# A change to a kernel

A Trainium2 kernel in Tile. Each change is traced through the code before it is run; then its result is given, and at the end why.

## The inputs

From the reference program:

~~~python
D_MODEL = 1024
BATCH = 1
SEQ = 256
DEPTH = 2
GRID_W = 64
CTX_LEN = 256
N_Q_HEADS = 8
N_KV_HEADS = 2
HEAD_DIM = 64
ATTN_WIDTH = N_Q_HEADS * HEAD_DIM
KV_WIDTH = N_KV_HEADS * HEAD_DIM
Q_BLOCK = 128
ROPE_THETA = 10000.0
POOL_WINDOWS = (2, 4, 8, 16)
N_POOL_GROUPS = 4
POOL_GROUP_DIM = 128
POOL_WIDTH = N_POOL_GROUPS * POOL_GROUP_DIM
MIX_IN_WIDTH = ATTN_WIDTH + 2 * KV_WIDTH + POOL_WIDTH
MIX_OUT_WIDTH = ATTN_WIDTH + POOL_WIDTH
CONV_WIDTH = D_MODEL
CONV_K = 3
N_EXPERTS = 16
EXPERT_FF = 1024
CAPACITY_FACTOR = 2
NORM_EPS = 1e-6
DEEPNORM_ALPHA = (2 * DEPTH) ** 0.25
DEEPNORM_BETA = (8 * DEPTH) ** -0.25
H_A = 8
NOPE = 64
ROPE_D = 32
V_A = 64
Q_LORA = 256
KV_LORA = 128
W_A = H_A * V_A
H_B = 8
HD_B = 64
W_B = H_B * HD_B
H_C = 8
HD_C = 64
W_C = H_C * HD_C
DECAY_LORA = 64
AAA_LORA = 64
MV_LORA = 32
SHIFT_COLS = 3 * W_C + DECAY_LORA + AAA_LORA
RWKV_DECAY_SCALE = 0.606531
GN_EPS = 64e-5
EPS = 1e-6
NEG_INF = -1e30
IN_COLS = sum(IN_SIZES)
def setup_inputs(seed=0):
    out = dict(first_inputs(seed))
    for name, value in second_inputs(seed + 1).items():
        if name != "x":
            out[name + "_2"] = value
    return out
def setup_inputs(seed=0):
    import zlib
    import numpy as np
    out = dict(_drawn_inputs(seed))
    spreads = {}
    factors = {'ctx': 8.0,
     'c_ctx': 3.175,
     'b_mod': 5.926,
     'q_norm_g': 8.0,
     'k_norm_g': 8.0,
     'pool_scale': 8.0,
     'mla_qa_g_2': 8.0,
     'mla_kva_g_2': 8.0,
     'mla_q_g_2': 8.0,
     'mla_knope_g_2': 8.0,
     'mla_krope_g_2': 8.0,
     'fox_q_g_2': 8.0,
     'fox_k_g_2': 8.0,
     'rwkv_k_k_2': 4.613,
     'rwkv_lnx_g_2': 6.202,
     'rwkv_lnx_b_2': 6.457}
    for name, (base, spread) in spreads.items():
        noise = np.random.default_rng([zlib.crc32(name.encode()), seed]).standard_normal(out[name].shape)
        drawn = base * np.exp(spread * noise) if base else spread * noise
        out[name] = __import__('jax').numpy.asarray(drawn.astype(out[name].dtype))
    for name, factor in factors.items():
        out[name] = (out[name] * factor).astype(out[name].dtype)
    return out
~~~

## The kernel

This version passes the check below. Parts that the changes do not touch are left out, as marked.

~~~python
import math
from contextlib import ExitStack
import numpy as np
import concourse.bass as bass
import concourse.tile as tile
from concourse import mybir
F32 = mybir.dt.float32
BF16 = mybir.dt.bfloat16
F32R = mybir.dt.float32r
U8 = mybir.dt.uint8
U32 = mybir.dt.uint32
AF = mybir.ActivationFunctionType
ALU = mybir.AluOpType
AX = mybir.AxisListType
PSUM = bass.MemoryType.PSUM
# ... lines 16 to 25 left out
def _col_list(i):
# ... lines 27 to 33 left out
    for l in range(2):
        for n in ("norm_g", "mla_qa_g", "mla_kva_g", "rwkv_mu", "rwkv_w0", "rwkv_a0",
                  "rwkv_k_k", "rwkv_k_a", "rwkv_r_k", "rwkv_lnx_g", "rwkv_lnx_b"):
            out.append((f"{n}{l}", _cols(i[n + "_2"][l])))
        for n in ("fox_q_g", "fox_k_g"):
            out.append((f"{n}{l}", _cols(np.tile(i[n + "_2"][l], 2))))
        bf = np.zeros((128, 1), np.float32)
        bf[32:40, 0] = i["fox_b_f_2"][l]
        out.append((f"fox_b_f{l}", bf))
    out.append(("rwkv_v0", _cols(i["rwkv_v0_2"][0])))
# ... lines 44 to 68 left out
def _consts():
    c = {}
    P = np.arange(128)
    ident = np.eye(128, dtype=np.float32)
    ones = np.ones((128, 128), np.float32)
    bones = (P[:, None] // 64 == P[None] // 64).astype(np.float32)
    selq = np.zeros((128, 4, 128), np.float32)
    for q in range(4):
        selq[32 * q, q] = 1.0
    selq = selq.reshape(128, 512)
    iota = np.broadcast_to(np.arange(256, dtype=np.float32), (128, 256))
    tokid = np.stack([P, P + 128], 1).astype(np.float32)
    m16 = (P[:, None] // 16 == P[None] // 16)
# ... lines 82 to 88 stand in the diff
        hsel[:64, j, 2 * j] = 1.0
# ... lines 90 to 96 stand in the diff
    inv = (np.float32(10000.0) ** (-np.arange(0, 32, 2, dtype=np.float32) / np.float32(32))).astype(np.float32)
    ang = np.concatenate([row[:, None] * inv, col[:, None] * inv], -1).astype(np.float32)
    cs, sn = np.cos(ang).astype(np.float32), np.sin(ang).astype(np.float32)
    cosi = np.repeat(cs, 2, axis=1)
    sini = np.stack([-sn, sn], -1).reshape(256, 64)
    lay = lambda t: t.reshape(2, 128, -1).transpose(1, 0, 2).reshape(128, -1)
    f1 += [("cosi", lay(cosi)), ("sini", lay(sini))]
    ang2 = (np.arange(256, dtype=np.float32)[:, None] * inv[None]).astype(np.float32)
    f2 += [("cos2", lay(np.cos(ang2).astype(np.float32))), ("sin2", lay(np.sin(ang2).astype(np.float32)))]
    c["cf"], c["cf1"], c["cf2"] = f, f1, f2
    t = np.arange(256)
    band = np.zeros((4, 256, 256), np.float32)
    for g, w in enumerate(POOL_WINDOWS):
        lo = np.maximum(t - w // 2, 0)
        hi = np.minimum(t + w // 2, 256)
        m = ((t[:, None] >= lo[None]) & (t[:, None] < hi[None])).astype(np.float32)
        band[g] = m / (hi - lo).astype(np.float32)[None] - np.eye(256, dtype=np.float32)
    c["band"] = np.ascontiguousarray(band.reshape(4, 2, 128, 256).transpose(2, 0, 1, 3).reshape(128, 2048))
    st = (P[:, None] < P[None]).astype(np.float32)
    inc = (P[:, None] <= P[None]).astype(np.float32)
# ... lines 117 to 119 left out
def _cat(n):
    return np.ascontiguousarray(np.concatenate([x for _, x in _C[n]], 1))
# ... lines 122 to 124 left out
def _prep(i):
# ... lines 126 to 129 left out
    a["ctxT"] = np.ascontiguousarray(i["ctx"][0].T)
# ... lines 131 to 136 left out
    a["pr"] = np.ascontiguousarray(np.broadcast_to(np.concatenate([rep[n] for n in sorted(_REPW)]), (128, _NREP)))
# ... lines 138 to 151 left out
class _K:
    def __init__(s, ctx, tc, I, out, dbg=None):
# ... lines 154 to 160 stand in the diff
        s.n += 1
        return f"{p}_{s.n}"
    def const(s, shape, dt=F32, name="k"):
        n = s.nm(name)
        return s.kp.tile(shape, dt, name=n, tag=n)
    def cload(s, n):
        w = sum(a.shape[1] for _, a in _C[n])
        t = s.const([128, w], name=n)
        s.nc.scalar.dma_start(t, s.I[n])
        o = 0
        for m, a in _C[n]:
# ... lines 172 to 185 stand in the diff
        s.nc.tensor.transpose(out, in_, s.ident)
    def tr2(s, out, in_, n):
        s.nc.tensor.transpose(out, in_, s.ident[:n, :n])
    def copy(s, out, in_, eng=None):
        if eng is None:
            s.flip ^= 1
            eng = "a" if s.flip else "v"
        if eng == "a":
            s.nc.scalar.copy(out, in_)
        elif eng == "v":
            s.nc.vector.tensor_copy(out, in_)
        else:
            s.nc.gpsimd.tensor_copy(out, in_)
    def aff(s, out, in_, sc, bi, eng=None):
        if eng is None:
# ... lines 201 to 211 left out
    def D(s, name, ap):
        if s.dbg is not None and name in s.dbg:
            s.nc.gpsimd.dma_start(s.dbg[name], ap)
    def col(s, n, a=0, b=None):
        o = _COLO[n]
        w = _COLW[n]
        return s.pc[:, o + a:o + (w if b is None else b)]
    def setup(s):
        nc, I = s.nc, s.I
        s.pc = s.const([128, _NCOL], name="pc")
        nc.scalar.dma_start(s.pc, I["pc"])
        s.cload("cf")
        s.prt = s.const([128, _NREP], name="prt")
        nc.scalar.dma_start(s.prt, I["pr"])
        s.mh = s.const([128, 1], name="mh")
# ... lines 227 to 229 left out
    def slot(s, name="wt"):
        return s.ring.tile([128, s.rw], F32, name=s.nm(name), tag="ring")
    def load_cols(s, src, c0, c1, name="wt"):
# ... lines 233 to 237 left out
    def load_rows(s, src, name="wt"):
# ... lines 239 to 253 left out
    def modcols(s, l, j, name):
# ... lines 255 to 260 left out
        for c in range(2 if l == 0 and j < 2 else 1):
            src = pt[:, :256].rearrange("p (i q r) -> p q i r", i=2, q=4)[:, :, :, 16 * c]
# ... lines 263 to 294 left out
        for tt in range(2):
# ... lines 296 to 302 left out
        for tt in range(2):
# ... lines 304 to 308 left out
        for (tt, hf), p in Y.items():
# ... lines 310 to 327 left out
    def fold(s, g, b, scale, shift):
        A = s.tiny(8, "fA")
        Bc = s.tiny(8, "fB")
        s.nc.vector.tensor_tensor(A, g, scale, op=ALU.mult)
# ... lines 332 to 345 left out
        for tt in range(2):
# ... lines 347 to 349 left out
    def block1(s):
        nc, I = s.nc, s.I
# ... lines 352 to 362 left out
        cT = s.w(8, "cT").rearrange("p (k t) -> p k t", k=8)
# ... lines 364 to 377 left out
        for l in range(2):
# ... lines 379 to 388 left out
            A, Bc = s.fold(s.col(f"ln_mix_g{l}"), s.col(f"ln_mix_b{l}"), m[l, 4][:, 0, :], m[l, 3][:, 0, :])
# ... lines 390 to 406 left out
    def qkrope(s, out, src, nh, g, rot):
        nc = s.nc
        sv = src.rearrange("p (h d) -> p h d", d=64)
        sq = s.w(2, "sq")[:, :nh * 64]
# ... lines 411 to 434 left out
    def mixer0(s, uT, ucT, m):
        nc, I = s.nc, s.I
# ... lines 437 to 466 left out
        for tt in range(2):
# ... lines 468 to 476 left out
        wp = s.load_cols(wi, 768, 1280)
        pn = s.w(4, "pn").rearrange("p (t d) -> p t d", t=2)
        for tt in range(2):
# ... lines 480 to 504 left out
        for j in range(4):
            PT = [s.w(4, "PT").rearrange("p (k t) -> p k t", k=4) for _ in range(2)]
            for tt in range(2):
                sp = [s.A("s") for _ in range(2)]
                P = [s.w(2, "P") for _ in range(2)]
# ... lines 510 to 525 left out
            po = s.B("po")
            for k in range(4):
                for g in range(2):
                    s.mm(po[64 * g:64 * g + 64, :256], V[:, k, 64 * g:64 * g + 64], PT[g][:, k, :], k == 0, k == 3,
                         tile_position=(0, 64 * g))
# ... lines 531 to 533 left out
        for tt in range(2):
# ... lines 535 to 541 left out
    def mixer1(s, xhat, m):
        nc, I = s.nc, s.I
        A, Bc = s.fold(s.col("ln_ffn_g0"), s.col("ln_ffn_b0"), m[1, 1][:, 0, :], m[1, 0][:, 0, :])
# ... lines 545 to 549 left out
        for hf in range(2):
            w = [s.load_cols(wc, 1024 * i + 512 * hf, 1024 * i + 512 * hf + 512) for i in (1, 2, 0)]
            for f4 in range(4):
                f = 4 * hf + f4
                pc = s.A("cv")
                pb = s.B("cvb")
# ... lines 556 to 579 left out
    def moe(s, l, xhat, A, Bc):
        nc, I = s.nc, s.I
# ... lines 582 to 586 left out
        for tt in range(2):
# ... lines 588 to 602 left out
        for tt in range(2):
# ... lines 604 to 622 left out
        for tt in range(2):
# ... lines 624 to 642 left out
        for e in range(16):
            ph = []
            for W in (I["w_exp_gate"], I["w_exp_up"]):
                p = s.B("gu")[:, :256]
                for hf in range(2):
                    w = s.load_rows(W[l, e, 512 * hf:512 * hf + 512, :])
                    for k in range(4):
                        for q in range(4):
                            s.mm(p[32 * q:32 * q + 32], xe2[hf][:, k, 32 * e:32 * e + 32],
                                 w[:, k, 256 * q:256 * q + 256], hf == 0 and k == 0, hf == 1 and k == 3,
                                 tile_position=(0, 32 * q))
                ph.append(p)
            sg = s.w(1, "sg")
            nc.scalar.activation(sg, ph[0], AF.Silu)
            nc.vector.tensor_tensor(sg, sg, ph[1], op=ALU.mult)
            pt = s.B("ht")
            for i in range(2):
                s.tr(pt[:, 128 * i:128 * i + 128], sg[:, 128 * i:128 * i + 128])
            hT = s.w(1, "hT").rearrange("p (i q c) -> p i q c", i=2, q=4)
            s.copy(hT.rearrange("p i q c -> p (i q c)"), pt[:, :256], "v")
            C = s.w(1, "C")
            nc.vector.tensor_scalar(C, s.iota, ig[:, e:e + 1], ig[:, 16 + e:17 + e], ALU.is_equal, ALU.mult)
            py = s.B("ye")[:, :256]
            for hf in range(2):
                w = s.load_rows(I["w_exp_down"][l, e, 512 * hf:512 * hf + 512, :])
                for k in range(4):
                    kt = 4 * hf + k
                    for q in range(4):
                        s.mm(py[32 * q:32 * q + 32], hT[:, kt % 2, kt // 2, :], w[:, k, 256 * q:256 * q + 256],
                             kt == 0, kt == 7, tile_position=(0, 32 * q))
            ye = s.w(1, "ye")
            s.copy(ye, py, "a")
            for tt in range(2):
                for q in range(4):
                    s.mm(F[q][:, 256 * tt:256 * tt + 256], C[32 * q:32 * q + 32, 128 * tt:128 * tt + 128],
                         ye[32 * q:32 * q + 32, :], e == 0 and tt == 0, e == 15, tile_position=(32 * q, 0),
                         skip_group_check=True)
        if s.dbg is not None and f"f{l}" in s.dbg:
            ft = s.w(8, "fdbg").rearrange("p (t d) -> p t d", t=2)
            for q in range(4):
                s.copy(ft[:, :, 256 * q:256 * q + 256], F[q].rearrange("p (t d) -> p t d", t=2))
            s.D(f"f{l}", ft)
        return s.y_moe(F), h
    def setup2(s):
        nc = s.nc
        s.imask = s.const([128, 512], U8, name="imask")
        imf = s.w(2, "imf")
        nc.scalar.dma_start(imf, s.I["imask"])
# ... lines 691 to 696 stand in the diff
        for l in range(2):
            t = s.const([128, 32], name="hb")
            for i, n in enumerate(("rwkv_w0", "rwkv_a0", "rwkv_v0")):
                if n == "rwkv_v0":
                    if l == 0:
                        continue
                    src = s.col(n)
                else:
                    src = s.col(f"{n}{l}")
                nc.vector.tensor_scalar_mul(t[:, 4 * i:4 * i + 4], src, 0.5)
            nc.vector.tensor_scalar(t[:, 12:16], s.col(f"rwkv_k_a{l}"), -1.0, 1.0, ALU.mult, ALU.add)
            nc.vector.tensor_scalar(t[:, 16:29], s.col(f"rwkv_mu{l}"), -1.0, 1.0, ALU.mult, ALU.add)
            s.hb.append(t)
# ... lines 710 to 720 stand in the diff
        hi = s.wp.tile([128, 1024], F32R, name=s.nm("wh"), tag="wh", bufs=s.wb["sp"])
        lo = s.wp.tile([128, 1024], F32R, name=s.nm("wl"), tag="wl", bufs=s.wb["sp"])
        hi = hi.rearrange("p (k n) -> p k n", n=n)
        lo = lo.rearrange("p (k n) -> p k n", n=n)
        s.split(src, hi, lo)
        return hi, lo
    def mm3(s, out, w, x, c0=0):
        wh, wl = w
# ... lines 729 to 735 left out
    def pairs(s, win, c0, n, hn):
        for c in range(0, n, 256):
            raw = s.load_cols(win, c0 + c, c0 + c + 256)
            p = s.A("pj")
            for i in range(2):
                s.mm3(p[:, 256 * i:256 * i + 256], s.split_w(raw[:, :, 128 * i:128 * i + 128]), hn)
# ... lines 742 to 748 stand in the diff
            t = s.w(1, "sxt")
            i = idx + j
            nc.gpsimd.tensor_scalar(t, b[:, j, 0:256], s.col(f"rwkv_mu{l}", i, i + 1), 1.0, ALU.mult, ALU.mult)
            nc.vector.scalar_tensor_tensor(out[:, j, :], b[:, j, 1:257], s.hb[l][:, 16 + i:17 + i], t,
                                           op0=ALU.mult, op1=ALU.add)
    def gate_T(s, win, c0, hn):
# ... lines 755 to 761 stand in the diff
        return u
    def o_parts(s):
        return [s.wp.tile([128, 4, 256], F32R, name=s.nm(n), tag=n, bufs=1) for n in ("oh", "ol")]
    def attn(s, prep, qT, kT, v, aug, scale, u):
        nc = s.nc
        oh, ol = s.o_parts()
        for g in range(2):
            po = s.B("po").rearrange("p (j t) -> p j t", j=2)
            for par in range(2):
                hs = [4 * g + par, 4 * g + par + 2]
                ppt = [s.B("ppt") for _ in range(2)]
                for h in hs:
                    if prep is not None:
                        prep(h)
                for tt in range(2):
                    n = 128 * (tt + 1)
                    sp = s.B("sp").rearrange("p (i k) -> p i k", i=2)
                    for i, h in enumerate(hs):
                        o = sp[:, i, :n]
                        s.mm(o, qT(h, tt), kT(h, n), True, False)
                        if aug is not None:
                            s.mm(o, *aug(h, tt, n), False, False)
                        s.mm(o[:, n - 128:n], s.identb, s.maskb, False, True)
                    mx = s.tiny(2, "mx")
                    sm = s.tiny(2, "sm")
                    P = s.wp.tile([128, 2, 256], F32, name=s.nm("P"), tag="P", bufs=2)
                    nc.vector.tensor_reduce(mx, sp[:, :, :n], axis=AX.X, op=ALU.max)
                    nc.vector.tensor_scalar_mul(mx, mx, -float(scale))
                    for i in range(2):
                        nc.scalar.activation(P[:, i, :n], sp[:, i, :n], AF.Exp, bias=mx[:, i:i + 1],
                                             scale=float(scale), accum_out=sm[:, i:i + 1])
                    nc.vector.reciprocal(sm, sm)
                    for i in range(2):
                        nc.gpsimd.tensor_scalar(P[:, i, :n], P[:, i, :n], sm[:, i:i + 1], 0.5, ALU.mult, ALU.mult)
                        if tt == 0:
                            s.tr(ppt[i][:, 0:128], P[:, i, 0:128])
                        else:
                            s.tr(ppt[i][:, 128:256], P[:, i, 0:128])
                            s.tr(ppt[i][:, 256:384], P[:, i, 128:256])
                for i, h in enumerate(hs):
                    PT = s.wp.tile([128, 384], F32, name=s.nm("PT"), tag="PT", bufs=2)
                    s.copy(PT, ppt[i][:, :384])
# ... lines 804 to 810 stand in the diff
    def merge(s, l, win, hn, b, o, mg):
# ... lines 812 to 818 stand in the diff
                raw = s.slot("wp").rearrange("p (k n) -> p k n", k=4)
                nc.sync.dma_start(raw, W[:, 512 * (q // 2):512 * (q // 2) + 512].rearrange("(k p) n -> p k n", p=128))
            w = s.split_w(raw[:, :, 256 * (q % 2):256 * (q % 2) + 256])
            p2 = s.A("pp")
# ... lines 823 to 830 left out
    def block2(s):
        nc, I = s.nc, s.I
        x = s.x2T
        s.nsp = 0
        for l in range(2):
            win = I["w_in_2"][l]
            pss = s.B("ss")
            sqs = []
            for k in range(8):
                sq = s.w(1, "sq")
                nc.scalar.activation(sq, x[:, k, :], AF.Square)
                sqs.append(sq)
            for tt in range(2):
                for k in range(8):
                    s.mm(pss[:, tt:tt + 1], sqs[k][:, 128 * tt:128 * tt + 128], s.ones[:, 0:1], k == 0, k == 7)
            r2 = s.tiny(2, "r2")
            s.rstd(r2, pss[:, 0:2], 2, 1 / 1024, EPS)
            dg = s.w(1, "dg").rearrange("p (t u) -> p t u", t=2)
            rs = s.B("rs")[:, :256]
            for tt in range(2):
                nc.vector.tensor_scalar_mul(dg[:, tt, :], s.ident, r2[:, tt:tt + 1])
                s.mm(rs[:, 128 * tt:128 * tt + 128], s.ones, dg[:, tt, :], True, True)
# ... lines 853 to 870 left out
            s.merge(l, win, hn, 0, oa, mg)
# ... lines 872 to 878 stand in the diff
            s.merge(l, win, hn, 2, oc, mg)
# ... lines 880 to 884 left out
            for q, p in s.pairs(I["w_out_2"][l], 0, 1024, (mh, mlo)):
                xv = x[:, 2 * q:2 * q + 2, :].rearrange("p j t -> p (j t)")
                nc.vector.tensor_tensor(xv, xv, p, op=ALU.add)
                if l == 1:
                    for tt in range(2):
                        po = s.B("xo")[:, :256]
                        for i in range(2):
                            s.tr(po[:, 128 * i:128 * i + 128], x[:, 2 * q + i, 128 * tt:128 * tt + 128])
                        o = s.w(1, "o")
                        s.copy(o, po)
                        nc.sync.dma_start(s.out[128 * tt:128 * tt + 128, 256 * q:256 * q + 256], o)
            s.D(f"xo{l}T", x)
    def rwkv_front(s, l, win, hn):
        nc, I = s.nc, s.I
        hb = s.hb[l]
        f = lambda t: t.rearrange("p j t -> p (j t)")
        wup = s.w(2, "wup")
        nc.scalar.dma_start(wup[0:64], I["rwkv_w_up_2"][l])
        nc.scalar.dma_start(wup[64:128], I["rwkv_a_up_2"][l])
        sl = s.slot("wl").rearrange("p (k n) -> p k n", k=8)
        nc.gpsimd.memset(sl[:, :, 168:256], 0.0)
        for a, b, c in ((0, 4520, 128), (128, 384, 32), (160, 2464, 8)):
            nc.sync.dma_start(sl[:, :, a:a + c], win[:, b:b + c].rearrange("(k p) n -> p k n", p=128))
        p = s.A("pl")
# ... lines 909 to 914 left out
        s.copy(kf, p[0:64, 256:512], "v")
        if l == 0:
            v = s.vf = s.const([128, 4, 256], name="vf")
# ... lines 918 to 921 left out
        if l == 1:
# ... lines 923 to 930 left out
            s.copy(vs, p, "v")
            for jj in range(2):
# ... lines 933 to 942 left out
                nc.vector.tensor_tensor(d, f(s.vf[:, 2 * jj:2 * jj + 2, :]), vv, op=ALU.subtract)
# ... lines 944 to 961 left out
        for jj in range(2):
            r, k, th, a, En, kk, sq, km = [fr[:, i, :] for i in range(8)]
            j2 = lambda t: t.rearrange("p (j t) -> p j t", j=2)
            _, p = next(rp)
            s.shiftmix(l, 2 * jj, p, j2(r))
            _, p = next(kp)
# ... lines 968 to 977 left out
            Lb = s.wp.tile([128, 4, 129], F32, name=s.nm("Lb"), tag="Lb", bufs=1)
# ... lines 979 to 997 left out
            nc.scalar.activation(sq, kk, AF.Square)
            p = s.B("pn")
            for c in range(2):
                for i in range(2):
                    j = 2 * jj + i
                    s.mm(p[:, 4 * c:4 * c + 4], sq[:, 256 * i + 128 * c:256 * i + 128 * c + 128],
                         s.hsel[:, 8 * j + 4 * jj:8 * j + 4 * jj + 4], i == 0, i == 1)
            iv = s.tiny(8, "iv")
# ... lines 1006 to 1008 left out
            for c in range(2):
# ... lines 1010 to 1012 left out
                for i in range(2):
                    s.tr(pi[:, 256 * i + 128 * c:256 * i + 128 * c + 128], ivb[:, 128 * i:128 * i + 128])
            nc.vector.tensor_tensor(kk, kk, pi, op=ALU.mult)
            for i in range(2):
                j = 2 * jj + i
                o = slice(256 * i, 256 * i + 256)
# ... lines 1019 to 1022 left out
            q = slice(4 * jj, 4 * jj + 4)
# ... lines 1024 to 1028 left out
            for i in range(2):
                j = 2 * jj + i
                o = slice(256 * i, 256 * i + 256)
                nc.vector.scalar_tensor_tensor(km[:, o], km[:, o], s.col(f"rwkv_r_k{l}", j, j + 1), r[:, o],
                                               op0=ALU.mult, op1=ALU.mult)
                s.mm(p[:, o], s.bones, km[:, o], True, True)
            nc.vector.tensor_tensor(f(bv[:, 2 * jj:2 * jj + 2, :]), p, f(v[:, 2 * jj:2 * jj + 2, :]), op=ALU.mult)
        return dict(kf=kf, KR=KR, BK=BK, bv=bv, vN=vN, sc=sc)
    def rwkv_core(s, l, R):
        nc = s.nc
        KR, BK, bv, vN, sc = R["KR"], R["BK"], R["bv"], R["vN"], R["sc"]
        yT = bv
# ... lines 1041 to 1060 stand in the diff
                s.mm(p[:, 256:512], BK[b0:b0 + 64, jc, 1, :], kr.rearrange("p x t -> p (x t)"), True, True)
# ... lines 1062 to 1070 stand in the diff
            for b in range(8):
# ... lines 1072 to 1078 stand in the diff
                nc.vector.tensor_tensor(t, M[:, 0:i, 0:i].rearrange("p j c -> p c j"),
                                        A16[:, i:i + 1, 0:i].to_broadcast([64, i, i]), op=ALU.mult)
                nc.vector.tensor_reduce(M[:, i, 0:i], t, axis=AX.X, op=ALU.add)
            nc.vector.tensor_copy(MT, M.rearrange("p t s -> p s t"))
            nc.scalar.dma_start(zM.rearrange("b h s t -> (b h) s t"), MT)
            for b in range(8):
                q = slice(16 * b, 16 * b + 16)
# ... lines 1086 to 1126 stand in the diff
                    s.mm(py[:, iv(i)], AT[:, h, 128:256], U[:, iv(i)], not c, False)
# ... lines 1128 to 1134 stand in the diff
                        s.mm(o, BN[:, 1, hv(h)], vN[:, 0, hv(h)], False, True, tile_position=(0, b0))
                    nc.vector.tensor_tensor(S[b0:b0 + 64], psn[b0:b0 + 64].rearrange("p (j v) -> p j v", j=4),
# ... lines 1137 to 1156 stand in the diff
            o = yT[:, :, 128 * c:128 * c + 128]
            nc.gpsimd.tensor_tensor(o, o, t.rearrange("p (j t) -> p j t", j=4), op=ALU.add)
        return yT
    def fox_front(s, l, win, hn, kf):
        nc = s.nc
        z = slice(32, 40)
        m = s.w(1, "fm")[z, :]
        e = s.w(1, "fe")[z, :]
        ff = s.w(1, "ff")[z, :]
        nc.vector.tensor_scalar(ff, kf[z, :], s.col(f"fox_b_f{l}")[z], None, ALU.add)
        nc.vector.scalar_tensor_tensor(e, ff, -1.0, ff, op0=ALU.mult, op1=ALU.min)
        nc.scalar.activation(e, e, AF.Exp)
        nc.scalar.activation(e, e, AF.Ln, bias=1.0)
# ... lines 1170 to 1189 stand in the diff
            for jj, p in s.pairs(win, c0, 512, hn):
                tv = t[:, 2 * jj:2 * jj + 2, :].rearrange("p j t -> p (j t)")
                nc.scalar.activation(tv, p, AF.Identity, scale=s.col(f"{n}{l}"))
                sq = s.w(2, "fsq")
                nc.scalar.activation(sq, p, AF.Square)
                ps = s.B("fs")
                for c in range(2):
                    for i in range(2):
                        j = 2 * jj + i
                        s.mm(ps[:, 4 * c:4 * c + 4], sq[:, 256 * i + 128 * c:256 * i + 128 * c + 128],
                             s.hsel[:, 8 * j + 4 * jj:8 * j + 4 * jj + 4], i == 0, i == 1)
                rs = s.tiny(8, "frs")
                s.rstd(rs, ps[:, 0:8], 8, 1 / 64, EPS)
                pr = s.B("fr")
                for c in range(2):
# ... lines 1205 to 1207 left out
                    for i in range(2):
                        s.tr(pr[:, 256 * i + 128 * c:256 * i + 128 * c + 128], rb[:, 128 * i:128 * i + 128])
                nc.vector.tensor_tensor(tv, tv, pr, op=ALU.mult)
            q.append(t)
        fv = s.f4("fv").rearrange("p (c f) -> p c f", c=2)
        for jj, p in s.pairs(win, 1952, 512, hn):
            t = s.w(2, "fvt")
            s.copy(t, p, "a")
            pv = s.B("fvp")
            for tt in range(2):
                for i in range(2):
# ... lines 1219 to 1229 stand in the diff
        cb = s.cos2[:, 16 * tt:16 * tt + 16].unsqueeze(1).to_broadcast([128, H, 16])
        sb = s.sin2[:, 16 * tt:16 * tt + 16].unsqueeze(1).to_broadcast([128, H, 16])
# ... lines 1232 to 1237 left out
        nc.gpsimd.tensor_tensor(tmp[3], x1, sb, op=ALU.mult)
        nc.vector.tensor_tensor(x1, tmp[0], tmp[1], op=ALU.subtract)
# ... lines 1240 to 1246 stand in the diff
        for i in range(3):
            if i == 2:
                p = s.A("pc")
# ... lines 1250 to 1252 left out
            nc.scalar.activation(cT[:, i, :], o, AF.Identity, scale=g)
            sq = s.w(1, "lsq")
            nc.scalar.activation(sq, o, AF.Square)
            for tt in range(2):
                s.mm(pr[:, 8 * i + tt:8 * i + tt + 1], sq[:, 128 * tt:128 * tt + 128], s.ones[:, 0:1], True, True)
        lr = s.tiny(4, "lr")
        l2 = s.tiny(4, "l2")
        t2 = s.tiny(2, "lt")
        nc.vector.tensor_copy(t2, pr[:, 0:2])
        nc.vector.tensor_tensor(lr[:, 0:2], t2, pr[:, 8:10], op=ALU.add)
        nc.vector.tensor_scalar(lr[:, 0:2], lr[:, 0:2], 1 / 256, EPS, ALU.mult, ALU.add)
        nc.vector.tensor_scalar(lr[:, 2:4], pr[:, 16:18], 1 / 128, EPS, ALU.mult, ALU.add)
# ... lines 1265 to 1268 left out
        for tt in range(2):
            s.tr2(pk[:, 32 * tt:32 * tt + 32], kf[0:32, 128 * tt:128 * tt + 128], 32)
        kq = s.tiny(2, "kq")
        junk = s.w(1, "junk")
        for tt in range(2):
            nc.scalar.activation(junk[:, :32], pk[:, 32 * tt:32 * tt + 32], AF.Square, accum_out=kq[:, tt:tt + 1])
        s.rstd(kq, kq, 2, 1 / 32, EPS)
        for tt in range(2):
# ... lines 1277 to 1279 left out
        qr = [s.f4("qr")[:, :768].rearrange("p (h d) -> p h d", h=8) for _ in range(2)]
        kb = [s.f4("kb")[:, :768].rearrange("p (h d) -> p h d", h=8) for _ in range(2)]
        mv = s.f4("mv").rearrange("p (t f) -> p t f", t=2)
        for hf in range(2):
# ... lines 1284 to 1287 left out
            h4 = slice(4 * hf, 4 * hf + 4)
            for tt in range(2):
                for x in range(2):
                    n, d = (384, 96) if x == 0 else (512, 64)
                    p = s.A("mq")[:, :n]
                    if x == 0:
                        for k in range(2):
                            s.mm(p, cT[:, k, 128 * tt:128 * tt + 128], wq[:, k, :], k == 0, k == 1)
                        pv = p.rearrange("p (h d) -> p h d", h=4)
                    else:
                        s.mm(p, cT[:, 2, 128 * tt:128 * tt + 128], wk, True, True)
# ... lines 1299 to 1302 left out
                    sq = s.w(2, "msq")[:, :4 * d].rearrange("p (h d) -> p h d", h=4)
                    nc.scalar.activation(sq, pv, AF.Square)
                    ss = s.tiny(4, "mss")
                    nc.vector.tensor_reduce(ss, sq, axis=AX.X, op=ALU.add)
# ... lines 1307 to 1313 left out
        for tt in range(2):
# ... lines 1315 to 1321 left out
        def prep(h):
            p = s.B("qkt")
            for x, t in enumerate((qr, kb)):
                for tt in range(2):
                    s.tr(p[:96, 256 * x + 128 * tt:256 * x + 128 * tt + 128], t[tt][:, h, :])
            qk[h] = s.wp.tile([128, 512], F32, name=s.nm("qk"), tag="qk", bufs=2)
            s.copy(qk[h][:96, :], p[:96, :])
        return (prep, lambda h, tt: qk[h][:96, 128 * tt:128 * tt + 128],
# ... lines 1330 to 1332 left out
def _body(tc, I, out, dbg=None, x2=None, only1=False):
    with ExitStack() as ctx:
# ... lines 1335 to 1343 stand in the diff
                k.block1()
        else:
            k.x2T = k.cp.tile([128, 8, 256], F32, name="x2T", tag="res")
# ... lines 1347 to 1356 stand in the diff
        k.block2()
_OUTS = [((256, 1024), "float32")]
def kernel(**inputs):
# ... lines 1360 to 1363 left out
    I = {n: nc.dram_tensor(n, a.shape, mybir.dt.from_np(a.dtype), kind="ExternalInput").ap()
# ... lines 1365 to 1369 left out
    return r.results[0]["out_0_dram"].reshape(1, 256, 1024)
~~~

## The check

Each version is built for the chip and then run in the instruction-level simulator with its race detector on. The run must end, and the outputs must be finite and agree with the reference within bounds. A version can fail by a data race, a semaphore race, a deadlock, NaN or inf, wrong values, a read of memory that it has not written, or a refusal by the build. The simulator fills memory that was never written with NaN and refuses most reads of bytes that still belong to an earlier tile. Tile gives a tile its slot at its first write; tiles of one tag take their slots in the order in which the code first writes them, while other ready work may be reordered; a deadlock over slots is found when the kernel is built.

## Change 1, to the kernel above

~~~diff
--- before.py
+++ after.py
@@ -82,7 +82,6 @@
     low = P[None] < P[:, None]
     o16 = (~m16 & low).astype(np.float32)
     cmask = np.where(P[None] <= P[:, None], 0.0, NEG).astype(np.float32)
-    id16 = np.broadcast_to(np.eye(16, dtype=np.float32).reshape(256), (128, 256))
     f = [("ident", ident), ("ones", ones)]
     hsel = np.zeros((128, 4, 8), np.float32)
     for j in range(4):
@@ -90,7 +89,7 @@
         hsel[64:, j, 2 * j + 1] = 1.0
     hsel = hsel.reshape(128, 32)
     f1 = [("selq", selq), ("iota", iota), ("tokid", tokid)]
-    f2 = [("bones", bones), ("o16", o16), ("cmask", cmask), ("hsel", hsel), ("id16", id16)]
+    f2 = [("bones", bones), ("o16", o16), ("cmask", cmask), ("hsel", hsel)]
     rows = 4
     row = np.repeat(np.arange(rows, dtype=np.float32), 64)
     col = np.tile(np.arange(64, dtype=np.float32), rows)
@@ -154,7 +153,6 @@
         s.ctx, s.tc, s.nc, s.I, s.out, s.dbg = ctx, tc, tc.nc, I, out, dbg
         s.cp = ctx.enter_context(tc.tile_pool(name="cp", bufs=1))
         s.kp = s.cp
-        s.ps = ctx.enter_context(tc.tile_pool(name="ps", bufs=4, space=PSUM))
         s.n = 0
         s.flip = 0
     def nm(s, p):
@@ -172,14 +170,18 @@
             setattr(s, m, t[:, o:o + a.shape[1]])
             o += a.shape[1]
     def A(s, name="pa"):
-        return s.ps.tile([128, 512], F32, name=s.nm(name), tag="A")
+        return s.ps.tile([128, 512], F32, name=s.nm(name), tag="A", bufs=s.pb["A"])
     def B(s, name="pb"):
-        return s.ps.tile([128, 512], F32, name=s.nm(name), tag="B")
+        return s.ps.tile([128, 512], F32, name=s.nm(name), tag="B", bufs=s.pb["B"])
     def w(s, kb, name="w", dt=F32, shape=None):
         t = s.wp.tile([128, kb * 256], dt, name=s.nm(name), tag=f"w{kb}", bufs=s.wb[kb])
         return t
+    def R(s, name="pr"):
+        return s.ps.tile([128, 512], F32, name=s.nm(name), tag="R", bufs=s.pb["R"])
+    def x(s, tag, n, bufs, dt=F32):
+        return s.wp.tile([128, n], dt, name=s.nm(tag), tag=tag, bufs=bufs)
     def tiny(s, n, name="t"):
-        return s.wp.tile([128, 32], F32, name=s.nm(name), tag="tiny", bufs=s.wb["t"])[:, :n]
+        return s.wp.tile([128, 16], F32, name=s.nm(name), tag="tiny", bufs=s.wb["t"])[:, :n]
     def mm(s, out, lhsT, rhs, st, sp, **kw):
         s.nc.tensor.matmul(out, lhsT=lhsT, rhs=rhs, start=st, stop=sp, **kw)
     def tr(s, out, in_):
@@ -691,6 +693,8 @@
         nc.gpsimd.tensor_copy(s.imask, imf)
         s.identb = s.const([128, 128], BF16, name="identb")
         s.maskb = s.const([128, 128], BF16, name="maskb")
+        s.onesr = s.const([128, 128], F32R, name="onesr")
+        nc.vector.tensor_copy(s.onesr, s.ones)
         nc.gpsimd.tensor_copy(s.identb, s.ident)
         nc.gpsimd.tensor_copy(s.maskb, s.cmask)
         s.hb = []
@@ -710,11 +714,7 @@
     def f4(s, name):
         return s.wp.tile([128, 1024], F32, name=s.nm(name), tag="f4", bufs=s.wb["f4"])
     def split(s, src, hi, lo):
-        s.nsp += 1
-        if s.nsp % 4 == 3:
-            s.nc.gpsimd.tensor_copy(hi, src)
-        else:
-            s.nc.scalar.copy(hi, src)
+        s.nc.scalar.copy(hi, src)
         s.nc.vector.tensor_tensor(lo, src, hi.bitcast(F32), op=ALU.subtract)
     def split_w(s, src):
         K, n = src.shape[1], src.shape[2]
@@ -742,7 +742,7 @@
             yield c // 256, p
     def shiftmix(s, l, idx, p, out, n=2):
         nc = s.nc
-        b = s.wp.tile([128, 2, 257], F32, name=s.nm("sx"), tag="sx", bufs=2)
+        b = s.wp.tile([128, 2, 257], F32, name=s.nm("sx"), tag="sx", bufs=1)
         nc.gpsimd.memset(b[:, :n, 0:1], 0.0)
         nc.scalar.copy(b[:, :n, 1:257], p[:, :256 * n].rearrange("p (j t) -> p j t", j=n))
         for j in range(n):
@@ -755,7 +755,7 @@
         nc = s.nc
         u = s.wp.tile([128, 4, 256], F32, name=s.nm("ug"), tag="ug", bufs=1)
         for j, p in s.pairs(win, c0, 512, hn):
-            t = s.w(2, "gt")
+            t = s.x("sg", 512, 2)
             nc.scalar.activation(t, p, AF.Tanh, scale=0.5)
             nc.vector.scalar_tensor_tensor(u[:, 2 * j:2 * j + 2, :].rearrange("p j t -> p (j t)"), t, 1.0, p,
                                            op0=ALU.add, op1=ALU.mult)
@@ -804,7 +804,7 @@
                     o = po[64 * par:64 * par + 64, i, :]
                     s.mm(o, v(h, 0), PT[:, 0:256], True, False, tile_position=(0, 64 * par))
                     s.mm(o[:, 128:256], v(h, 1), PT[:, 256:384], False, True, tile_position=(0, 64 * par))
-            t = s.w(2, "ot").rearrange("p (j t) -> p j t", j=2)
+            t = s.x("ot", 512, 1).rearrange("p (j t) -> p j t", j=2)
             nc.vector.tensor_tensor(t, po, u[:, 2 * g:2 * g + 2, :], op=ALU.mult)
             s.split(t, oh[:, 2 * g:2 * g + 2, :], ol[:, 2 * g:2 * g + 2, :])
         return oh, ol
@@ -812,7 +812,7 @@
         nc = s.nc
         W = s.I[("w_pa_2", "w_pb_2", "w_pc_2")[b]][l]
         for q, p in s.pairs(win, 5160 + 1024 * b, 1024, hn):
-            t = s.w(2, "sg")
+            t = s.x("sg", 512, 2)
             nc.scalar.activation(t, p, AF.Tanh, scale=0.5)
             nc.gpsimd.tensor_scalar(t, t, 0.5, 0.5, ALU.mult, ALU.add)
             if q % 2 == 0:
@@ -872,7 +872,7 @@
             u = s.gate_T(win, 4648, hn)
             oc = s.o_parts()
             for g in range(2):
-                t = s.w(2, "ot").rearrange("p (j t) -> p j t", j=2)
+                t = s.x("ot", 512, 1).rearrange("p (j t) -> p j t", j=2)
                 nc.vector.scalar_tensor_tensor(t, yT[:, 2 * g:2 * g + 2, :], 0.5, u[:, 2 * g:2 * g + 2, :],
                                                op0=ALU.mult, op1=ALU.mult)
                 s.split(t, oc[0][:, 2 * g:2 * g + 2, :], oc[1][:, 2 * g:2 * g + 2, :])
@@ -1041,20 +1041,20 @@
         S = s.wp.tile([128, 4, 64], F32, name=s.nm("S"), tag="S", bufs=1)
         BN = s.w(4, "BN").rearrange("p (x f) -> p x f", x=2)
         for x in range(2):
-            p = s.B("bn")
+            p = s.R("bn")
             for j in range(4):
                 s.tr(p[:, 128 * j:128 * j + 128], BK[:, 2 * j, x, :])
             s.copy(BN[:, x, :], p)
         hv = lambda h: slice(64 * h, 64 * h + 64)
         iv = lambda i: slice(64 * i, 64 * i + 64)
-        dq = [nc.scalar, nc.gpsimd]
+        dq = [nc.scalar, nc.sync]
         for c in range(2):
             AT = s.wp.tile([128, 8, 512], F32, name=s.nm("AT"), tag="w16", bufs=1)
             nc.gpsimd.memset(AT, 0.0)
             for h in range(8):
                 b0 = 64 * (h % 2)
                 jc = 2 * (h // 2) + c
-                p = s.B("at")
+                p = s.R("at")
                 kr = KR[b0:b0 + 64, jc]
                 s.mm(p[:, 0:128], kr[:, 0, :], BK[b0:b0 + 64, jc, 0, :], True, True)
                 s.mm(p[:, 128:256], BK[b0:b0 + 64, jc, 0, :], kr[:, 1, :], True, True)
@@ -1062,9 +1062,9 @@
                 nc.vector.copy_predicated(AT[:, h, :], s.imask, p)
             A16 = s.wp.tile([64, 16, 16], F32, name=s.nm("A16"), tag="A16", bufs=1)
             M = s.wp.tile([64, 16, 16], F32, name=s.nm("M"), tag="M", bufs=1)
-            MT = s.w(1, "MT")[:64].rearrange("p (a b) -> p a b", a=16)
-            tm = s.w(1, "tm")[:64]
-            M16 = s.w(4, "M16").rearrange("p (h t) -> p h t", h=8)
+            MT = s.x("r1", 256, 3)[:64].rearrange("p (a b) -> p a b", a=16)
+            tm = s.x("r1", 256, 3)[:64]
+            M16 = s.x("M16", 1024, 1).rearrange("p (h t) -> p h t", h=8)
             nc.gpsimd.memset(M16, 0.0)
             zA = s.dp.tile([8, 8, 16, 16], F32, name=s.nm("zA"), tag="zA")
             zM = s.dp.tile([8, 8, 16, 16], F32, name=s.nm("zM"), tag="zM")
@@ -1072,7 +1072,8 @@
                 q = slice(16 * b, 16 * b + 16)
                 dq[b % 2].dma_start(zA[b].rearrange("h t s -> t h s"), AT[q, :, q])
             nc.scalar.dma_start(A16, zA.rearrange("b h t s -> (b h) t s"))
-            nc.vector.tensor_copy(M.rearrange("p a b -> p (a b)"), s.id16[:64])
+            nc.gpsimd.memset(M, 0.0)
+            nc.gpsimd.memset(M.rearrange("p a b -> p (a b)")[:, ::17], 1.0)
             nc.vector.tensor_scalar_mul(A16, A16, -1.0)
             for i in range(1, 16):
                 t = tm[:, :i * i].rearrange("p (c j) -> p c j", c=i)
@@ -1086,41 +1087,41 @@
                 dq[b % 2].dma_start(M16[q, :, q], zM[b].rearrange("h s t -> s h t"))
             nc.gpsimd.tensor_tensor(AT[:, :, 0:128], AT[:, :, 0:128], s.o16.unsqueeze(1).to_broadcast([128, 8, 128]),
                                     op=ALU.mult)
-            NT = s.w(4, "NT").rearrange("p (h t) -> p h t", h=8)
+            NT = AT[:, :, 0:128]
             for g in range(2):
-                p = s.B("nt")
+                p = s.R("nt")
                 for i in range(4):
                     h = 4 * g + i
                     s.mm(p[:, 128 * i:128 * i + 128], AT[:, h, 0:128], M16[:, h, :], True, True)
-                s.copy(NT[:, 4 * g:4 * g + 4, :].rearrange("p h t -> p (h t)"), p, "a")
-            y = s.w(2, "y")
+                s.copy(NT[:, 4 * g:4 * g + 4, :], p.rearrange("p (h t) -> p h t", h=4), "a")
+            y = s.x("ry", 512, 1)
             yv = y.rearrange("p (j par v) -> p par j v", par=2, v=64)
             for par in range(2):
                 hs = [par, par + 2, par + 4, par + 6]
                 b0 = 64 * par
-                px = s.B("px")[:, :256]
+                px = s.R("px")[:, :256]
                 for i, h in enumerate(hs):
                     if c:
                         s.mm(px[:, iv(i)], KR[b0:b0 + 64, 2 * i + c, 0, :], S[b0:b0 + 64, i, :], True, False)
                     s.mm(px[:, iv(i)], AT[:, h, 256:384], vN[:, c, hv(h)], not c, True)
-                X = s.w(1, "X")
+                X = s.x("r1", 256, 3)
                 s.copy(X, px, "a")
-                pm = s.B("pm")[:, :256]
+                pm = s.R("pm")[:, :256]
                 for i, h in enumerate(hs):
                     s.mm(pm[:, iv(i)], M16[:, h, :], X[:, iv(i)], True, True)
-                MX = s.w(1, "MX")
+                MX = s.x("rmx", 256, 1)
                 s.copy(MX, pm, "v")
                 U = MX
                 for it in range(7):
-                    pu = s.B("pu")[:, :256]
+                    pu = s.R("pu")[:, :256]
                     for i, h in enumerate(hs):
                         s.mm(pu[:, iv(i)], NT[:, h, :], U[:, iv(i)], True, True)
-                    U = s.w(1, "U")
+                    U = s.x("r1", 256, 3)
                     if it < 6:
                         nc.vector.tensor_tensor(U, MX, pu, op=ALU.subtract)
                     else:
                         nc.vector.tensor_tensor(U, pu, MX, op=ALU.subtract)
-                py = s.B("py")[:, :256]
+                py = s.R("py")[:, :256]
                 for i, h in enumerate(hs):
                     if c:
                         s.mm(py[:, iv(i)], KR[b0:b0 + 64, 2 * i + c, 1, :], S[b0:b0 + 64, i, :], True, False)
@@ -1128,7 +1129,7 @@
                     s.mm(py[:, iv(i)], AT[:, h, 384:512], vN[:, c, hv(h)], False, True)
                 s.copy(yv[:, par], py.rearrange("p (j v) -> p j v", j=4), "a")
                 if c == 0:
-                    psn = s.B("psn")[:, :256]
+                    psn = s.R("psn")[:, :256]
                     for i, h in enumerate(hs):
                         o = psn[b0:b0 + 64, iv(i)]
                         s.mm(o, BN[:, 0, hv(h)], U[:, iv(i)], True, False, tile_position=(0, b0))
@@ -1137,20 +1138,20 @@
                                             sc[b0:b0 + 64].unsqueeze(2).to_broadcast([64, 4, 64]), op=ALU.mult)
             s.D(f"yr{l}{c}", y)
             y8 = y.rearrange("p (h v) -> p h v", h=8)
-            mu = s.tiny(8, "mu")
+            mu = s.x("rt", 8, 2)
             nc.vector.tensor_reduce(mu, y8, axis=AX.X, op=ALU.add)
             nc.vector.tensor_scalar_mul(mu, mu, 1 / 64)
             nc.vector.tensor_tensor(y8, y8, mu.unsqueeze(2).to_broadcast([128, 8, 64]), op=ALU.subtract)
-            sq = s.w(2, "gsq")
+            sq = s.x("rg", 512, 1)
             nc.scalar.activation(sq, y, AF.Square)
-            va = s.tiny(8, "va")
+            va = s.x("rt", 8, 2)
             nc.vector.tensor_reduce(va, sq.rearrange("p (h v) -> p h v", h=8), axis=AX.X, op=ALU.add)
             s.rstd(va, va, 8, 1 / 64, GN_EPS)
             nc.vector.tensor_tensor(y8, y8, va.unsqueeze(2).to_broadcast([128, 8, 64]), op=ALU.mult)
-            p = s.B("yt")
+            p = s.R("yt")
             for j in range(4):
                 s.tr(p[:, 128 * j:128 * j + 128], y[:, 128 * j:128 * j + 128])
-            t = s.w(2, "ya")
+            t = s.x("rg", 512, 1)
             for j in range(4):
                 s.aff(t[:, 128 * j:128 * j + 128], p[:, 128 * j:128 * j + 128], s.col(f"rwkv_lnx_g{l}", j, j + 1),
                       s.col(f"rwkv_lnx_b{l}", j, j + 1), "a")
@@ -1170,20 +1171,14 @@
         nc.vector.tensor_scalar(m, ff, 0.0, None, ALU.min)
         nc.vector.tensor_tensor_scan(ff, m, e, 0.0, ALU.add, ALU.subtract)
         cr = s.wp.tile([128, 4, 256], F32R, name=s.nm("cr"), tag="oh", bufs=1)
-        nc.vector.tensor_scalar_mul(m, ff, 8.0)
         nc.vector.tensor_scalar_mul(e, ff, -8.0)
-        for i, t in enumerate((m, e)):
-            nc.vector.tensor_copy(cr[z, 2 * i, :], t)
-            nc.vector.tensor_tensor(cr[z, 2 * i + 1, :], t, cr[z, 2 * i, :].bitcast(F32), op=ALU.subtract)
-        AQ = s.wp.tile([128, 4, 256], F32R, name=s.nm("AQ"), tag="f4", bufs=s.wb["f4"])
+        nc.vector.tensor_copy(cr[z, 0, :], e)
+        nc.vector.tensor_tensor(cr[z, 1, :], e, cr[z, 0, :].bitcast(F32), op=ALU.subtract)
         AK = s.wp.tile([128, 4, 256], F32R, name=s.nm("AK"), tag="f4", bufs=s.wb["f4"])
-        for t in (AQ, AK):
-            nc.gpsimd.memset(t.bitcast(F32), 1.0)
         for par in range(2):
             for i in range(2):
                 a = 64 * par + i
-                nc.scalar.dma_start(AQ[a:a + 1].bitcast(F32), cr[32 + par:40:2, i, :].bitcast(F32))
-                nc.scalar.dma_start(AK[a + 2:a + 3].bitcast(F32), cr[32 + par:40:2, 2 + i, :].bitcast(F32))
+                nc.scalar.dma_start(AK[a:a + 1].bitcast(F32), cr[32 + par:40:2, i, :].bitcast(F32))
         q = []
         for x, (n, c0) in enumerate((("fox_q_g", 928), ("fox_k_g", 1440))):
             t = s.f4("fqk").rearrange("p (j t) -> p j t", j=4)
@@ -1219,11 +1214,11 @@
                     s.tr(pv[:, 256 * tt + 128 * i:256 * tt + 128 * i + 128], t[:, 256 * i + 128 * tt:256 * i + 128 * tt + 128])
             s.copy(fv[:, :, 256 * jj:256 * jj + 256], pv.rearrange("p (c f) -> p c f", c=2))
         b = lambda h: slice(64 * (h % 2), 64 * (h % 2) + 64)
-        b4 = lambda h: slice(64 * (h % 2), 64 * (h % 2) + 4)
+        b2 = lambda h: slice(64 * (h % 2), 64 * (h % 2) + 2)
         return (None, lambda h, tt: q[0][b(h), h // 2, 128 * tt:128 * tt + 128],
                 lambda h, n: q[1][b(h), h // 2, 0:n],
                 lambda h, kt: fv[:, kt, 64 * h:64 * h + 64],
-                lambda h, tt, n: (AQ[b4(h), h // 2, 128 * tt:128 * tt + 128], AK[b4(h), h // 2, 0:n]),
+                lambda h, tt, n: (s.onesr[b2(h)], AK[b2(h), h // 2, 0:n]),
                 0.125)
     def rope2(s, x, tt, H):
         nc = s.nc
@@ -1240,7 +1235,7 @@
         nc.vector.tensor_tensor(x2, tmp[2], tmp[3], op=ALU.add)
     def mla_front(s, l, win, hn, kf):
         nc, I = s.nc, s.I
-        cT = s.f4("cT").rearrange("p (i t) -> p i t", i=4)
+        cT = s.wp.tile([128, 3, 256], F32, name=s.nm("cT"), tag="cT", bufs=1)
         pr = s.B("lat")
         raws = [s.load_cols(win, 0, 256), s.load_cols(win, 256, 384)]
         p = s.A("pc")
@@ -1335,9 +1330,11 @@
         k = _K(ctx, tc, I, out, dbg)
         k.setup()
         k.rw = 4096
+        k.pb = {"A": 4, "B": 4, "R": 0}
         if x2 is None:
             with ExitStack() as c1:
                 k.ring = c1.enter_context(tc.tile_pool(name="ring", bufs=6))
+                k.ps = c1.enter_context(tc.tile_pool(name="ps1", bufs=1, space=PSUM))
                 k.wp = k.kp = c1.enter_context(tc.tile_pool(name="wp", bufs=1))
                 k.cload("cf1")
                 k.wb = {1: 8, 2: 5, 4: 4, 8: 5, "t": 8}
@@ -1347,10 +1344,12 @@
             tc.nc.sync.dma_start(k.x2T, I[x2])
         if only1:
             return
+        k.pb = {"A": 2, "B": 3, "R": 3}
+        k.ps = ctx.enter_context(tc.tile_pool(name="ps2", bufs=1, space=PSUM))
         k.ring = ctx.enter_context(tc.tile_pool(name="ring2", bufs=2))
         k.rw = 2048
         k.wp = k.kp = ctx.enter_context(tc.tile_pool(name="wp2", bufs=1))
-        k.wb = {1: 8, 2: 4, 4: 5, 8: 2, "t": 16, "f4": 6, "sp": 2}
+        k.wb = {1: 6, 2: 3, 4: 3, 8: 2, "t": 16, "f4": 5, "sp": 2}
         k.dp = ctx.enter_context(tc.tile_pool(name="dp", bufs=2, space=bass.MemoryType.DRAM))
         k.cload("cf2")
         k.setup2()
~~~

### Trace

1. Diff, in order.
- Constants: `id16` leaves `_consts` and `f2`.
- `__init__`: PSUM pool `ps` goes. `A`/`B` take `bufs=s.pb[...]`. New `R` (PSUM tag "R") and `x` (SBUF tag, own bufs). `tiny` shrinks from 32 to 16 columns.
- `setup2`: new `onesr`, [128,128] F32R.
- `split`: hi always on ScalarE. `sx` bufs 2→1.
- `gate_T` and `merge`: tag "sg", 2 bufs. `attn` and block2: tag "ot", 1 buf.
- `rwkv_core`: PSUM B→R, DMA queue gpsimd→sync, tags r1 (3), M16, ry, rmx, rt (2), rg; M built by two memsets; `NT` becomes `AT[:, :, 0:128]`.
- `fox_front`: AQ and both memsets go; AK keeps two rows per parity; `b2` replaces `b4`.
- `mla_front`: cT gets its own tag.
- `_body`: block1 pool ps1 with A 4, B 4; block2 pool ps2 with A 2, B 3, R 3; w1 6, w2 3, w4 3, f4 5.

2. Is `id16` still read? Its printed reader is replaced by `nc.gpsimd.memset(M, 0.0)` and the memset over `[:, ::17]`. Flat indices 0,17,...,255 are 16 elements, the diagonal of each 16×16 block. M is fully written before `M[:, 0:i, 0:i]` is read. Same value as before, and Pool writes only SBUF here.

3. Does `tiny` of 16 columns fit? Printed requests are 2, 4 and 8. `ig` reaches column 31, but the line that allocates it is left out, so nothing rests on it.

4. PSUM count. Phase 1: 4+4 = 8 banks. ps1 is entered in `c1` and closed before ps2, which holds 2+3+3 = 8 banks of 2 KiB. That is exactly PSUM, so space is met. The question is whether the live set per tag fits, because B drops from 4 to 3.

5. Does tag R fit 3? In the solve, px is copied to X, pm to MX, then each pu is consumed by the subtract that makes the next U. One R tile is needed at a time, and py and psn each end at their copy or update. Three slots suffice.

6. Does tag r1 fit 3? First writes run tm, MT, X, U0...U6. Each U_n needs only U_(n-1) and MX (tag rmx). tm ends at the last reduce, MT at the DMA to zM. At most two or three are live, and every release lies earlier in the code than the write that needs it.

7. `NT` in place: for g=0 the matmuls read `AT[:, h, 0:128]` for h 0–3 into p, then `s.copy(NT[:, 4 * g:4 * g + 4, :], ...)` writes only h 0–3, after p exists. Group g=1 reads h 4–7, untouched. Columns 128–511 are used later unchanged. No bytes are lost.

8. `fox_front`: AK is no longer memset. The DMAs write rows a = 64*par + i: 0, 1, 64, 65. `AK[b2(h)]` reads 0:2 or 64:66, so each row read was written. `onesr` is written by the `tensor_copy` in `setup2`. Both operands are F32R with 2 contraction rows at partition 0 or 64. The dropped query-side term is one constant per score row, and softmax over keys removes it. The values agree.

9. Single buffers: `sx` with one slot is filled and drained inside one `shiftmix`. `ot` ends at `split`, before the next g. `rg` holds gsq, done at the reduce, then ya. `ry` for c=1 is first written after c=0's transposes in code order. Each closes on an earlier last reader. cT is [128,3,256], and indices 0–2 are used.

10. Tag A at 2: in `merge`, pj and pp; in `mla_front`, two "pc". Each printed pair is two. The generators in `rwkv_front` have left-out lines, so no claim is made there.

11. Tag B at 3 in `attn`. B tiles: `po`, `ppt` (two), `sp` (one per tt), plus `qkt` in prep for MLA. Slots are given at first write, so the order must be walked.
g=0, par=0: any qkt tiles are copied out at once. sp(tt0) is written, then read by max and Exp. The transposes first write ppt0 and ppt1. sp(tt1) takes the third slot: {ppt0, ppt1, sp1}. After its Exp, sp1 is free. Then `s.copy(PT, ppt[i][:, :384])` and the first `s.mm(o, v(h, 0), ...)` write po. par=0 fits in 3.

12. g=0, par=1: po was allocated per g, above the par loop. Its last reader is `nc.vector.tensor_tensor(t, po, u[:, 2 * g:2 * g + 2, :], ...)` after both par trips, so it holds one slot throughout.
tt=0: sp takes a second slot and is freed after Exp. `s.tr(ppt[i][:, 0:128], ...)` first writes ppt0 and ppt1. Held: {po, ppt0, ppt1}, all three.
tt=1: `s.mm(o, qT(h, tt), kT(h, n), True, False)` first writes sp(tt1) and needs a fourth slot.

13. Can one of the three be released first? ppt0 and ppt1 end at the PT copies, which read columns 0:384. Columns 128:384 come from P at tt=1, which comes from sp(tt1). po ends after par=1's matmuls, which need PT and so those same ppt tiles. The cycle is sp(tt1) → slot → ppt or po → sp(tt1). Can reordering help? Tiles of one tag are first written in code order, and ppt0, ppt1 precede sp(tt1), so no. The old 4 slots held exactly {po, ppt0, ppt1, sp}. `attn` has no hunk on these allocations, and all come from `s.B` with `bufs=s.pb["B"]` = 3.

14. Is `attn` reached? The call lines are left out, but `merge(l, win, hn, 0, oa, mg)` consumes such a pair, and both front functions return its argument tuple. prep=None or not makes no difference to step 12.

15. SBUF: growth (sg 4 KiB, M16 4, r1 3, cT 3, ot, ry, rg 2 each, rmx 1, onesr 0.5) against savings (w4 8, f4 4, w1 2, w2 2, sx 2, tiny 1, id16 1) is about +1.5 KiB. The total cannot be formed from the printed lines.

16. Weighing: data flow, operands and the new tags hold where printed. The fault is the B tag, three slots for four simultaneously needed tiles in the second parity of `attn`, on every schedule. The slot deadlock is expected when the kernel is built. The remaining doubt is the unseen SBUF total.

Verdict before the run: it deadlocks (chance of passing: 4 in 100).

### Result

The version deadlocked.

~~~text
DeadlockException: Deadlock detected!
Tile sx_916_6523 (needed by I-6524, InstMemset from kernel.py::746) is waiting for a slot of tag 'sx' of pool 'wp2' (bufs=1); all of that tag's slots are held by sx_906_6454.
Tile Lb_985_6967 (needed by I-6970, InstMemset from kernel.py::981) is waiting for a slot of tag 'Lb' of pool 'wp2' (bufs=1); all of that tag's slots are held by Lb_956_6765.
Tile M16_1075_7386 (needed by I-7387, InstMemset from kernel.py::1068) is waiting for a slot of tag 'M16' of pool 'wp2' (bufs=1); all of that tag's slots are held by M16_1011_7082.
Tile M_1072_7383 (needed by I-7399, InstMemset from kernel.py::1075) is waiting for a slot of tag 'M' of pool 'wp2' (bufs=1); all of that tag's slots are held by M_1008_7079.
Tile sq_883_6325 (needed by I-6326, InstActivation from kernel.py::841) is waiting for a slot of tag 'w1' of pool 'wp2' (bufs=6); all of that tag's slots are held by sq_877_6313, sq_878_6315, sq_879_6317, sq_880_6319, sq_881_6321, sq_882_6323.
Tile wh_912_6467 (needed by I-6469, InstTensorCopy from kernel.py::717) is waiting for a slot of tag 'wh' of pool 'wp2' (bufs=2); all of that tag's slots are held by wh_901_6397, wh_903_6425.
Tile wt_936_6618 (needed by I-6619, InstDMACopy from kernel.py::238) is waiting for a slot of tag 'ring' of pool 'ring2' (bufs=2); all of that tag's slots are held by wt_910_6464, wt_919_6532.
If the tiles on a line above must be live at the same time, raise bufs= for their tag or give some of them another tag.
  line 1366, in kernel: with tile.TileContext(nc) as tc:
~~~

## Trying a fix

Tag w1 has bufs=6, and sq_877 to sq_882 hold all six while sq_883 waits. In block2 the list `sqs` gathers eight squares, and the loop with `tt` outside reads all eight for column 0 before it reads the first again for column 1. So eight must be live; `k.wb = {1: 6,` set this off. The other waits stand behind it. Consuming each square for both columns at once leaves one needed and costs no SBUF, unlike 8 slots. The columns share a bank, so only the very first matmul may start, as in moe. The message does not reach tag B, but steps 12 and 13 hold: `po`, two `ppt` and `sp` need four slots. B takes 4, and R, which needs one tile at a time, takes 2.

~~~diff
--- before.py
+++ after.py
@@ -836,12 +836,10 @@
             win = I["w_in_2"][l]
             pss = s.B("ss")
-            sqs = []
             for k in range(8):
                 sq = s.w(1, "sq")
                 nc.scalar.activation(sq, x[:, k, :], AF.Square)
-                sqs.append(sq)
-            for tt in range(2):
-                for k in range(8):
-                    s.mm(pss[:, tt:tt + 1], sqs[k][:, 128 * tt:128 * tt + 128], s.ones[:, 0:1], k == 0, k == 7)
+                for tt in range(2):
+                    s.mm(pss[:, tt:tt + 1], sq[:, 128 * tt:128 * tt + 128], s.ones[:, 0:1],
+                         k == 0 and tt == 0, k == 7, skip_group_check=True)
             r2 = s.tiny(2, "r2")
             s.rstd(r2, pss[:, 0:2], 2, 1 / 1024, EPS)
@@ -1345,5 +1343,5 @@
         if only1:
             return
-        k.pb = {"A": 2, "B": 3, "R": 3}
+        k.pb = {"A": 2, "B": 4, "R": 2}
         k.ps = ctx.enter_context(tc.tile_pool(name="ps2", bufs=1, space=PSUM))
         k.ring = ctx.enter_context(tc.tile_pool(name="ring2", bufs=2))
~~~

Each square is now released after two matmuls, so six slots suffice. The single start clears the bank's bits; column 1 then overwrites once and accumulates, so the sums agree. PSUM stays at 2+4+2 = 8 banks, and attn gets its four B slots. SBUF does not grow. The remaining risk is a further shortage in left-out lines, in tags w1, w2, w4, f4 or A, which this first deadlock could have hidden. Chance of passing: 72 in 100.

The patched version deadlocked.

~~~text
DeadlockException: Deadlock detected!
Tile Lb_1699_11298 (needed by I-11301, InstMemset from kernel.py::979) is waiting for a slot of tag 'Lb' of pool 'wp2' (bufs=1); all of that tag's slots are held by Lb_1670_11096.
Tile M_1786_11714 (needed by I-11730, InstMemset from kernel.py::1073) is waiting for a slot of tag 'M' of pool 'wp2' (bufs=1); all of that tag's slots are held by M_1722_11410.
Tile M16_1789_11717 (needed by I-11718, InstMemset from kernel.py::1066) is waiting for a slot of tag 'M16' of pool 'wp2' (bufs=1); all of that tag's slots are held by M16_1725_11413.
Tile vm_1638_10916 (needed by I-10917, InstTensorTensor from kernel.py::941) is waiting for a slot of tag 'w2' of pool 'wp2' (bufs=3); all of that tag's slots are held by nu_1637_10910, vu_1633_10900, wup_1603_10686.
[cut]
~~~

### A second try, on top of the first

The first fault is gone: neither `sq` nor tag B is named in the lines shown, and the build reached the l == 1 part of rwkv_front. Another shortage, hidden before, shows. Tag w2 has bufs=3; wup_1603, vu_1633 and nu_1637 hold all three and vm_1638 waits. `wup` is allocated ahead of the l == 1 block and likely last read after it, in left-out lines. Four are live there, and change 1 cut w2 from 4 to 3 in `k.wb`. The M16, M and Lb waits likely stand behind it; the message is cut. A repair must supply a fourth 512-column slot. Tag `sg` has two of that size, idle until gate_T, so moving `wup` there restores the old count and keeps the saving.

~~~diff
--- before.py
+++ after.py
@@ -897,5 +897,5 @@
         hb = s.hb[l]
         f = lambda t: t.rearrange("p j t -> p (j t)")
-        wup = s.w(2, "wup")
+        wup = s.x("sg", 512, 2)
         nc.scalar.dma_start(wup[0:64], I["rwkv_w_up_2"][l])
         nc.scalar.dma_start(wup[64:128], I["rwkv_a_up_2"][l])
~~~

While `wup` lives, w2 has three slots for the rest, as many as the four old slots left beside it. Tag `sg` is otherwise used in gate_T and merge, one tile at a time, neither of which is open inside rwkv_front, so its two slots suffice. SBUF does not grow. The risk left is a shortage in the cut part of the message, such as w1 or f4, or a fault after scheduling. Chance of passing: 77 in 100.

The patched version passed the check.

The check confirms that all slot shortages are gone; the patched version was not run on a chip. The patch cures the fault. It gives up one R slot, and `wup` now shares tag `sg` with `gate_T` and `merge`. That four w2 tiles overlap was inferred partly from left-out lines. "must supply a fourth 512-column slot" is too strong: a shorter lifetime would also serve. No run tested the `k.pb` hunk alone.

## Why change 1 failed

The rule that decides is Tile's: a tile keeps its slot until its last reader, and code order gives out the slots of a tag. The old table's `1: 8` matched the eight squares.

The second fault, in `rwkv_front`, follows the same rule on tag w2: a long-lived tile counts against every shorter one allocated during its life. There `wup` is such a tile, and the old `2: 4` left three slots beside it. The change took `ot`, `sg` and other short-lived tiles off w2, which eased the tag elsewhere, but none of those is taken inside `rwkv_front`, so the need there likely did not fall with the count.

In `attn` the old `bufs=4` of the PSUM pool gave tag B its fourth slot.

On a chip. The build stops while the instructions are being ordered, so no program exists and nothing reaches a chip.

The trace in hindsight. The outcome was foreseen from a shortage other than the one reported: steps 12 and 13 decided on tag B in `attn`, but the message of the change's own run has no B line, and no step counted the eight squares of `block2`.

Step 16 is false: "The remaining doubt is the unseen SBUF total". Tags w1 and w2 were short as well. Step 15 counted those two cuts only as 2 KiB saved each.

The B argument recounts correctly: po, two ppt and sp make four tiles for three slots. No run showed it, since the first build stopped earlier and both tries already had four B slots.

Steps 10 and 14 rested partly on left-out lines.

To carry over. When a change lowers the slot count of a shared tag, count, at each first write of a tile of that tag, the earlier tiles of the tag that still have a reader to come. Loops that collect tiles in a list, and tiles that stay live across a loop or a whole function, are where the count grows. Do this for each lowered tag, even after one shortage has been found.
